# A change to a kernel

A Trainium2 kernel in Tile. Each change is traced through the code before it is run; then its result is given, and at the end why.

## The inputs

From the reference program:

~~~python
D_MODEL = 1024
BATCH = 1
SEQ = 512
DEPTH = 2
CHUNK = 64
Q_BLOCK = 128
PLE_DIM = 256
RMS_EPS = 1e-6
SB_HEADS = 8
SB_HEAD_DIM = 64
SB_WIDTH = SB_HEADS * SB_HEAD_DIM
DA_HEADS = 4
DA_HEAD_DIM = 64
DA_V_DIM = 2 * DA_HEAD_DIM
DA_QK_WIDTH = DA_HEADS * 2 * DA_HEAD_DIM
DA_WIDTH = DA_HEADS * DA_V_DIM
ROPE_THETA = 500000.0
ROPE_DIM = DA_HEAD_DIM // 4
N_GROUPS = 4
EXPERTS_PER_GROUP = 8
N_EXPERTS = N_GROUPS * EXPERTS_PER_GROUP
TOP_K = 2
EXPERT_HIDDEN = 256
MOE_BLOCK = 256
IN_SIZES = (SB_WIDTH, SB_WIDTH, SB_WIDTH, DA_QK_WIDTH, DA_QK_WIDTH, DA_WIDTH, D_MODEL, D_MODEL)
IN_WIDTH = sum(IN_SIZES)
IN_OFFSETS = tuple(int(o) for o in np.cumsum(IN_SIZES)[:-1])
kernel_name = "hybrid_stickbreak_diffattn_hmoe_block"
_drawn_inputs = setup_inputs
def setup_inputs(seed: int = 0) -> dict:
    key = jax.random.key(seed)
    ks = jax.random.split(key, 26)
    D = D_MODEL
    def nrm(k, shape, scale):
        return jax.random.normal(k, shape, jnp.float32) * scale
    def gain(k, shape):
        return 1.0 + 0.02 * jax.random.normal(k, shape, jnp.float32)
    offset = jax.random.randint(ks[2], (BATCH, 1), 0, 4096, dtype=jnp.int32)
    positions = (offset + jnp.arange(SEQ, dtype=jnp.int32)[None, :]).astype(jnp.int32)
    return {
        "x": nrm(ks[0], (BATCH, SEQ, D), 1.0),
        "p": nrm(ks[1], (DEPTH, BATCH, SEQ, PLE_DIM), 1.0),
        "positions": positions,
        "g_mix": gain(ks[3], (DEPTH, D)),
        "w_in": nrm(ks[4], (DEPTH, D, IN_WIDTH), D ** -0.5),
        "lam_q1": nrm(ks[5], (DEPTH, DA_HEAD_DIM), 0.1),
        "lam_k1": nrm(ks[6], (DEPTH, DA_HEAD_DIM), 0.1),
        "lam_q2": nrm(ks[7], (DEPTH, DA_HEAD_DIM), 0.1),
        "lam_k2": nrm(ks[8], (DEPTH, DA_HEAD_DIM), 0.1),
        "g_subln": gain(ks[9], (DEPTH, DA_V_DIM)),
        "w_br_a": nrm(ks[10], (DEPTH, SB_WIDTH, D), SB_WIDTH ** -0.5),
        "w_br_b": nrm(ks[11], (DEPTH, DA_WIDTH, D), DA_WIDTH ** -0.5),
        "w_o": nrm(ks[12], (DEPTH, D, D), D ** -0.5),
        "g_ffn": gain(ks[13], (DEPTH, D)),
        "w_router_group": nrm(ks[14], (DEPTH, D, N_GROUPS), D ** -0.5),
        "b_router_group": nrm(ks[15], (DEPTH, N_GROUPS), 0.01),
        "w_router_expert": nrm(ks[16], (DEPTH, D, N_EXPERTS), D ** -0.5),
        "b_router_expert": nrm(ks[17], (DEPTH, N_EXPERTS), 0.01),
        "w_exp_gate": nrm(ks[18], (DEPTH, N_EXPERTS, D, EXPERT_HIDDEN), D ** -0.5),
        "w_exp_up": nrm(ks[19], (DEPTH, N_EXPERTS, D, EXPERT_HIDDEN), D ** -0.5),
        "w_exp_down": nrm(ks[20], (DEPTH, N_EXPERTS, EXPERT_HIDDEN, D), EXPERT_HIDDEN ** -0.5),
        "g_ple": gain(ks[21], (DEPTH, D)),
        "w_ple": nrm(ks[22], (DEPTH, PLE_DIM, D), PLE_DIM ** -0.5),
        "w_ple_gate": nrm(ks[23], (DEPTH, D, D), D ** -0.5),
        "g_final": gain(ks[24], (D,)),
    }
def setup_inputs(seed=0):
    import zlib
    import numpy as np
    out = dict(_drawn_inputs(seed))
    spreads = {}
    factors = {'b_router_group': 4.077, 'g_ple': 15.944, 'g_final': 8.113, 'b_router_expert': 2.849}
    for name, (base, spread) in spreads.items():
        noise = np.random.default_rng([zlib.crc32(name.encode()), seed]).standard_normal(out[name].shape)
        drawn = base * np.exp(spread * noise) if base else spread * noise
        out[name] = __import__('jax').numpy.asarray(drawn.astype(out[name].dtype))
    for name, factor in factors.items():
        out[name] = (out[name] * factor).astype(out[name].dtype)
    return out
~~~

## The kernel

This version passes the check below. Parts that the changes do not touch are left out, as marked.

~~~python
import math
from contextlib import ExitStack
import numpy as np
import concourse.bass as bass
import concourse.tile as tile
from concourse import mybir
from concourse.bass import ds
from concourse._compat import with_exitstack
F32 = mybir.dt.float32
F32R = mybir.dt.float32r
BF = mybir.dt.bfloat16
I32 = mybir.dt.int32
AF = mybir.ActivationFunctionType
OP = mybir.AluOpType
AX = mybir.AxisListType
PSUM = bass.MemoryType.PSUM
DRAM = bass.MemoryType.DRAM
L = 2
S = 512
D = 1024
NT = S // 128
KT = D // 128
EPS = 1e-6
NG = 4
# ... lines 25 to 46 stand in the diff
    return r
class Pair:
    def __init__(self, hi, lo):
        self.hi, self.lo = hi, lo
    def __getitem__(self, key):
        return Pair(self.hi[key], self.lo[key])
@with_exitstack
def trunk(ctx: ExitStack, tc: tile.TileContext, a, out):
    nc = tc.nc
    const = ctx.enter_context(tc.tile_pool(name="const", bufs=1))
    base = -(-nc.sbuf_base // 64) * 64
    nc.alloc_sbuf_tensor("arena", [128, 19 * 2048], F32, align_bytes=64)
    taken = [0]
    ps = ctx.enter_context(tc.tile_pool(name="ps", bufs=1, space=PSUM))
# ... lines 61 to 67 stand in the diff
        taken[0] += 1
        return nc.alloc_sbuf_tensor_at(f"{name}{taken[0]}", shape, dt, offset=base + int(i * 8192)).ap()
    def place(i):
# ... lines 71 to 73 left out
    def slot(i, shape, dt, name):
        if i == 20:
            return places[0].tile(shape, dt, name=name, tag="s20", bufs=1)
        return at(place(i), shape, dt, name)
    def p_proj():
        return ps.tile([128, 512], F32, name="proj", tag="proj", bufs=2)
    def p_z():
        return ps.tile([128, 512], F32, name="z", tag="z", bufs=4)
    def p_av():
        return ps.tile([128, 512], F32, name="av", tag="av", bufs=2)
    def mm3(o, lhs, rhs, start, stop, **kw):
        nc.tensor.matmul(o, lhs.hi, rhs.hi, start=start, stop=False, **kw)
        nc.tensor.matmul(o, lhs.hi, rhs.lo, start=False, stop=False, **kw)
        return nc.tensor.matmul(o, lhs.lo, rhs.hi, start=False, stop=stop, **kw)
# ... lines 88 to 90 left out
    def warm(n):
        p = p_z()
        for i in range(n):
            last = nc.tensor.matmul(p, onesb, onesb[:, None, :].to_broadcast([128, 4, 128]), start=True, stop=True)
        return last
    def f(ap):
        return ap.bitcast(F32)
    split_lo = [None]
    def split(src, dst, scale=None, eng=nc.vector):
        if scale is None:
            r = nc.scalar.activation(dst.hi, src, AF.Copy)
            split_lo[0] = eng.tensor_tensor(dst.lo, src, f(dst.hi), op=OP.subtract)
        else:
            r = nc.scalar.activation(dst.hi, src, AF.Copy, scale=scale)
            nc.vector.scalar_tensor_tensor(dst.lo, src, scale, f(dst.hi), op0=OP.mult, op1=OP.subtract)
        return r
    def sigmoid(dst, src):
        nc.scalar.activation(dst, src, AF.Abs)
        nc.scalar.activation(dst, dst, AF.Exp, scale=-1.0)
        nc.scalar.activation(dst, dst, AF.Ln, bias=1.0)
        nc.vector.scalar_tensor_tensor(dst, src, 0.0, dst, op0=OP.min, op1=OP.subtract)
        return nc.scalar.activation(dst, dst, AF.Exp)
    nc.scalar.preload_act_table_set("natural_log_exp_and_others")
    tmpc = ExitStack()
    temp = tmpc.enter_context(tc.tile_pool(name="temp", bufs=1, side="right"))
    ident = const.tile([128, 128], F32, name="ident")
    nc.vector.memset(ident, 0.0)
    nc.gpsimd.affine_select(ident, ident, pattern=[[1, 128]], compare_op=OP.not_equal, fill=1.0,
                            base=0, channel_multiplier=-1)
    identb = const.tile([128, 128], BF, name="identb")
    nc.vector.tensor_copy(identb, ident)
    scr = temp.tile([128, 128], F32, name="scr")
    nc.vector.memset(scr, -1.0)
    negones = const.tile([128, 128], F32R, name="negones")
    nc.vector.tensor_copy(negones, scr)
    scr2 = temp.tile([128, 128], F32, name="scr2")
    nc.gpsimd.affine_select(scr2, scr, pattern=[[-1, 128]], compare_op=OP.is_ge, fill=0.0,
                            base=0, channel_multiplier=1)
    negtri = const.tile([128, 128], F32R, name="negtri")
# ... lines 130 to 132 left out
    onesb = const.tile([128, 128], BF, name="onesb")
    nc.vector.memset(onesb, 1.0)
    later = temp.tile([128, 128], F32, name="later")
    nc.gpsimd.affine_select(later, ones, pattern=[[1, 128]], compare_op=OP.is_gt, fill=0.0,
# ... lines 137 to 149 stand in the diff
    nc.vector.memset(qrow, 0.0)
    nc.vector.memset(qrow[0:1, :64], 1.0)
    krow = const.tile([128, 128], BF, name="krow")
    nc.vector.memset(krow, 0.0)
    nc.vector.memset(krow[0:1, 64:], NEG)
    zrow = const.tile([1, NT * (NG + NE)], BF, name="zrow")
    nc.vector.memset(zrow, 0.0)
    mhalf = const.tile([128, 1], F32, name="mhalf")
    nc.vector.memset(mhalf, -0.5)
    epsc = const.tile([128, 1], F32, name="epsc")
    nc.vector.memset(epsc, EPS)
# ... lines 161 to 175 stand in the diff
    rb = const.tile([128, L, NG + NE], F32, name="rb")
    gb = const.tile([128, D], F32, name="gb")
    gcol = const.tile([128, 2, KT], F32, name="gcol")
    rs = const.tile([128, NT], F32, name="rs")
    cos = const.tile([128, NT, 8], F32, name="cos")
    sin = const.tile([128, NT, 8], F32, name="sin")
    def rotary(temp, after):
        posi = temp.tile([128, NT], I32, name="posi")
        nc.sync.dma_start(posi, a["pos"])
        with tc.issue_after(after.ins):
# ... lines 186 to 223 left out
        nc.vector.tensor_reduce(lsum, lprod, axis=AX.X, op=OP.add)
# ... lines 225 to 230 left out
    npool = ctx.enter_context(tc.tile_pool(name="norm", bufs=1))
    normed = [None]
    def norm(src, gain):
        pool = npool
        ss = pool.tile([128, 1], F32, name="ss", tag="ss", bufs=4)
        xs = pool.tile([128, D], F32, name="xs", tag="xs", bufs=2)
        nc.scalar.activation(xs, src, AF.Square, accum_out=ss)
# ... lines 238 to 249 left out
    class Halves:
        def __init__(self, s, name):
            self.t = [Pair(slot(s[h], [128, 4, 512], F32R, f"{name}h{h}"),
                           slot(s[2 + h], [128, 4, 512], F32R, f"{name}l{h}")) for h in range(2)]
# ... lines 254 to 259 left out
        def __init__(self, srcs, raws, his=(7, 8), pieces=1, first=(), eng=nc.vector, pool=(), depth=None, quick=()):
            self.pool, self.pooled = pool, None
            self.eng = eng
            self.first = first
            self.srcs, self.raw, self.low, self.done, self.i = srcs, {}, {}, {}, 0
            self.raws, self.his, self.pieces = raws, his, pieces
            self.depth = depth or len(raws)
            self.quick = quick
            self.nsplit = 0
        def load(self, i, eng=nc.sync, parts=1):
            if i < len(self.srcs) and i not in self.raw:
                src, shape = self.srcs[i][:2]
                s = self.raws[i % len(self.raws)]
                self.raw[i] = slot(s, list(shape), F32, "raw")
                self.low[i] = None if s == 20 else slot(s, list(shape), F32R, "wlo")
                for c in range(parts):
                    n = shape[1] // parts
                    self.loaded = eng.dma_start(self.raw[i][:, c * n:(c + 1) * n], src[:, c * n:(c + 1) * n])
                if len(self.srcs[i]) > 2 and self.srcs[i][2] is not None:
                    gain = self.srcs[i][2][:, :, None].to_broadcast(list(shape))
                    nc.gpsimd.tensor_tensor(self.raw[i], self.raw[i], gain, op=OP.mult)
# ... lines 281 to 285 left out
        def split(self, i, part=None, one=None):
# ... lines 287 to 332 left out
        def get(self, ahead=1):
            self.i += 1
            for j in range(ahead + 1):
                self.split(self.i - 1 + j)
            return self.done[self.i - 1]
        def ahead(self, less=0, split=False):
            if split:
                for j in range(len(self.his) - less):
                    self.split(self.i + j)
            for i in range(self.i, min(self.i + self.depth, len(self.srcs))):
                s = [self.raws[j % len(self.raws)] for j in range(i + 1)]
                if s[-1] in s[self.i - less:-1]:
                    break
                self.load(i)
    streams = [Stream([(a["win"][l, c], (128, KT, 256)) for c in range(20)]
                      + [(a["wo"][l, c], (128, KT, 256)) for c in range(4)], (5, 4, 9), pieces=2, first=(17, 15), eng=nc.gpsimd, quick=((8,0),(8,1),(9,0)))
               for l in range(L)]
    for l in range(L):
# ... lines 351 to 353 left out
        ws2 = Stream([(a["wple"][l], (128, 2, D))] + [(a["wpg"][l, c], std, gcol[:, 1]) for c in range(4)], (10, 6, 4, 9), pieces=4, first=(5,))
        if l == 0:
# ... lines 356 to 358 left out
            wk = first.enter_context(tc.tile_pool(name="first", bufs=1))
# ... lines 360 to 370 left out
        wk = work.enter_context(tc.tile_pool(name=f"att{l}", bufs=1))
# ... lines 372 to 395 left out
            def __init__(self, i, kl):
                u = slot(17 + i % 2, [128, 4, 512], F32R, "qk")
                self.q, self.k, self.kl = (u[:, 0], u[:, 1]), (u[:, 2], u[:, 3]), kl
# ... lines 399 to 565 left out
        for h in range(4):
            av = p_av()
            es = [da_scores(qk, 0), da_scores(qk, 1)]
# ... lines 569 to 594 left out
        wk = work.enter_context(tc.tile_pool(name=f"mrg{l}", bufs=1))
# ... lines 596 to 598 left out
        for dt in range(KT):
            w = ws1.get()
            sg = npool.tile([128, 2, 512], F32, name="sg", tag="xs", bufs=2)
            sg = [sg[:, 0], sg[:, 1]]
# ... lines 603 to 607 left out
            for j, (yT, nm) in enumerate(((yaT, "bra"), (ybT, "brb"))):
                raw = wk.tile([128, 4, 128], F32, name="brw", tag="brw", bufs=3)
# ... lines 610 to 613 left out
                p = p_av()
                mm(p, lambda k: br[:, k], lambda k: yT[:, k], 4)
                nc.vector.tensor_tensor(sg[j], sg[j], p, op=OP.mult)
            nc.vector.tensor_tensor(sg[0], sg[0], sg[1], op=OP.add)
            split(sg[0], mT[dt // 4][:, dt % 4])
        x = [slot(13 + h, [128, 2, D], F32, f"x{h}") for h in range(2)]
# ... lines 620 to 625 left out
        nc.vector.tensor_tensor(rw, rw, gcol[:, 0, :, None].to_broadcast([128, KT, NG + NE]), op=OP.mult)
        work.close()
        work = ctx.enter_context(ExitStack())
        keep = work.enter_context(tc.tile_pool(name=f"moe{l}", bufs=1))
# ... lines 630 to 649 stand in the diff
            eq = wk.tile(shape, F32, name=f"{nm}{t0}")
            nc.vector.tensor_tensor(eq, src, m[:, :, :, None].to_broadcast(shape), op=OP.is_equal)
            eqf = eq.rearrange("p t g e -> p (t g) e")
            io = iota32[:, None, :n].to_broadcast([128, shape[1] * groups, n])
            nc.vector.scalar_tensor_tensor(eqf, eqf, -99.0, io, op0=OP.mult, op1=OP.add)
            mi = wk.tile(shape[:3], F32, name=f"{nm}i{t0}")
            nc.vector.tensor_reduce(mi, eq, axis=AX.X, op=OP.min)
            nc.vector.tensor_tensor(oh, eq, mi[:, :, :, None].to_broadcast(shape), op=OP.is_equal)
        last_place = [None]
        def route(t0, t1):
            ts = slice(t0, t1)
            n = t1 - t0
            wide = [128, n, NG, EG]
            el = lg[:, ts, NG:].rearrange("p t (g e) -> p t g e", g=NG)
            oh = [wk.tile(wide, F32, name=f"oh{i}{t0}") for i in range(2)]
            first_max(el, top[:, 0, ts], oh[0], t0, t1, NG, EG, "ra")
            first_max(lg[:, ts, None, :NG], gmx[:, ts, None], goh[:, ts, None], t0, t1, 1, NG, "rg")
            e2 = wk.tile(wide, F32, name=f"rest{t0}")
            flat = "p t g e -> p t (g e)"
            nc.vector.scalar_tensor_tensor(e2.rearrange(flat), oh[0].rearrange(flat), NEG, lg[:, ts, NG:],
                                           op0=OP.mult, op1=OP.add)
            first_max(e2, top[:, 1, ts], oh[1], t0, t1, NG, EG, "rb")
# ... lines 672 to 695 stand in the diff
        ssq = wk.tile([128, NT, 3], F32, name="ssq")
        xs, spare = {}, None
        def part(t, i, cols=None):
            c0, n = cols or PARTS[i]
            xc = x[:, t][:, c0 * 256:(c0 + n) * 256]
            junk = wk.tile([128, 512], F32, name="junk", tag="junk", bufs=1)[:, :n * 256]
            nc.scalar.activation(junk, xc, AF.Square, accum_out=ssq[:, t, i:i + 1])
            first = 0 if spare else 1
            if i == first:
                xs[t] = (spare or npool).tile([128, D], F32, name="xs", tag="xs", bufs=4 if spare else 2)
            if i >= first:
                cs = slice(0 if i == first else c0 * 256, (c0 + n) * 256)
                nc.gpsimd.tensor_tensor(xs[t][:, cs], x[:, t][:, cs], gb[:, cs], op=OP.mult)
        def rstd(t):
            ss = wk.tile([128, 1], F32, name="ss", tag="ss", bufs=2)
            nc.vector.tensor_reduce(ss, ssq[:, t], axis=AX.X, op=OP.add)
# ... lines 712 to 715 left out
        def turned(t, i):
            c0, n = PARTS[i]
            pt = p_z()[:, :n * 256]
# ... lines 719 to 731 left out
        for half in range(2):
            ws = [ws1.get(), ws1.get(0)]
            for cc, t in PAIRED if half else [(c, t) for c in range(2) for t in range(NT)]:
# ... lines 735 to 743 left out
                if untold:
                    unsummed.append(turned(*untold.pop(0)))
                if c:
                    part(t, c - 1)
                if c < 3:
                    if c:
                        untold.append((t, c - 1))
# ... lines 751 to 753 left out
                while unsummed:
                    logits(*unsummed.pop(0))
                last_logits = logits(*turned(t, c - 1))
# ... lines 757 to 763 stand in the diff
                if t:
                    route(0 if t == 1 else t, t + 1)
        low.close()
        xgs = work.enter_context(tc.tile_pool(name=f"rows{l}", bufs=1, side="right"))
        places[0] = xgs
        ring = [gb] + [npool.tile([128, D], F32, name="ring", tag="xs", bufs=2) for i in range(2)]
        turns = [0]
# ... lines 771 to 798 stand in the diff
        nc.scalar.activation(gx, gx, AF.Exp)
        gp = wt("gp", [128, NT])
        nc.vector.tensor_reduce(gp, gx, axis=AX.X, op=OP.add)
        dm = wt("dm", [128, NT, NG])
        nc.vector.tensor_tensor(dm, top[:, 1], top[:, 0], op=OP.subtract)
        nc.vector.tensor_tensor(dm, dm, goh, op=OP.mult)
        m2 = wt("m2", [128, NT])
        nc.vector.tensor_reduce(m2, dm, axis=AX.X, op=OP.add)
        nc.scalar.activation(m2, m2, AF.Exp)
        m1 = wt("m1", [128, NT])
        nc.vector.tensor_scalar(m1, m2, 1.0, None, op0=OP.add)
        nc.vector.tensor_tensor(gp, gp, m1, op=OP.mult)
# ... lines 811 to 884 stand in the diff
                wa = wk.tile([128, 4, 512], F32, name="fwa")
# ... lines 886 to 892 stand in the diff
                nc.vector.tensor_scalar(cnt, cnt, 1.0, None, op0=OP.add)
                for t in range(NT):
                    tl = ring[1]
                    nc.sync.dma_start(tl, td[t * 128:(t + 1) * 128, :])
                    tT = ring[2].rearrange("p (k n) -> p k n", k=KT)
                    for h, p in transposed(tl):
                        nc.vector.tensor_copy(tT[:, 4 * h:4 * h + 4], p)
                    col = wk.tile([128, NE], F32, name="col")
                    nc.vector.tensor_tensor(col, ovg[:, t], oh, op=OP.mult)
                    cs = wk.tile([128, 1], F32, name="cs")
                    nc.vector.tensor_reduce(cs, col, axis=AX.X, op=OP.add)
# ... lines 904 to 910 stand in the diff
                        nc.tensor.transpose(pt[:, c * 128:(c + 1) * 128], sg[:, c * 128:(c + 1) * 128], ident)
                    nc.scalar.activation(hid, pt[:, :256].rearrange("p (c n) -> p c n", c=2), AF.Copy)
                    for h in range(2):
                        py = p_av()
                        for c in range(2):
                            nc.tensor.matmul(py, hid[:, c], wd[:, c, h * 512:(h + 1) * 512], start=c == 0, stop=c == 1)
                        xc = x[:, t][:, h * 512:(h + 1) * 512]
                        nc.vector.scalar_tensor_tensor(xc, py, cs, xc, op0=OP.mult, op1=OP.add)
# ... lines 919 to 1004 stand in the diff
        for t in range(NT):
            p = p_z()
            for k in range(2):
# ... lines 1008 to 1036 stand in the diff
            r = rs[:, t:t + 1]
            nc.scalar.activation(r, ss, AF.Ln, scale=1.0 / D, bias=epsc[:, 0:1])
            nc.scalar.activation(r, r, AF.Exp, scale=-0.5)
# ... lines 1040 to 1047 stand in the diff
        work = ctx.enter_context(ExitStack())
        wk = work.enter_context(tc.tile_pool(name=f"ple{l}", bufs=1))
        ssq = wk.tile([128, NT, 3], F32, name="ssq2")
        nc.vector.memset(ssq, 0.0)
        xs, spare = {}, wk
        for half in range(2):
            ws = [ws2.get(), ws2.get(0)]
            if half:
                if l + 1 < L:
                    odd[0] = not odd[0]
                    for i in range(2):
                        streams[l + 1].split(i)
                    odd[0] = not odd[0]
            banks = {}
            for cc, t in PAIRED:
# ... lines 1063 to 1079 left out
                    s = wk.tile([128, 512], F32, name="ps", tag="ps", bufs=3)[:, :n]
# ... lines 1081 to 1091 left out
                if c == 3:
                    r = rstd(t)
                    rows = slice(t * 128, (t + 1) * 128)
# ... lines 1095 to 1108 left out
class XTile:
    def __init__(self, halves):
        self.h = halves
# ... lines 1112 to 1114 left out
def _layout(i):
# ... lines 1116 to 1127 left out
    wgu = np.concatenate([wg, wu], 3).reshape(L, NE, 2, 4, 128, 2 * HID).transpose(0, 1, 2, 4, 3, 5)
    wdn = np.asarray(i["w_exp_down"]).reshape(L, NE, 2, 128, D).transpose(0, 1, 3, 2, 4)
# ... lines 1130 to 1168 left out
~~~

## The check

Each version is built for the chip and then run in the instruction-level simulator with its race detector on. The run must end, and the outputs must be finite and agree with the reference within bounds. A version can fail by a data race, a semaphore race, a deadlock, NaN or inf, wrong values, a read of memory that it has not written, or a refusal by the build. The simulator fills memory that was never written with NaN and refuses most reads of bytes that still belong to an earlier tile. Tile gives a tile its slot at its first write; tiles of one tag take their slots in the order in which the code first writes them, while other ready work may be reordered; a deadlock over slots is found when the kernel is built.

## Change 1, to the kernel above

~~~diff
--- before.py
+++ after.py
@@ -25,22 +25,22 @@
 EG = 8
 NE = NG * EG
 HID = 256
-CAP = 112
+CAP = 64
 NP = NE // 2
-BIG = 1024.0
+BIG = 2048.0
 NEG = -1e30
 INV_FREQ = [1.0, 0.1939227432012558, 0.03760603070259094, 0.007292664609849453,
             0.0014142135623842478, 0.00027424818836152554, 5.3182957344688475e-05,
             1.0313385246263351e-05]
 PAIRED = [(0, 0), (0, 1), (1, 0), (1, 1), (0, 2), (1, 2), (0, 3), (1, 3)]
 PARTS = [(0, 2), (2, 1), (3, 1)]
-EXPERT_SLOTS = [0, 1, 2, 3, 11, 12, 15, 16, 10, 6, 5, 4, 17, 20, 18, 9]
-def parted(i):
-    return i % 2 == 1 and i != 3
-def expert_slots():
+EXPERT_SLOTS = [0, 1, 2, 3, 15, 16, 11, 12, 10, 6, 17, 18, 5, 4, 9, 7, 8, 20]
+LAST_FREE = {10, 6, 4, 9, 5, 7, 8, 11, 12}
+SPILL_AT = 8
+def expert_slots(n):
     q, r = list(EXPERT_SLOTS), []
-    for k in range(3 * NE):
-        s = next(s for s in q if s != 20 or k % 3 == 1 and k >= 13 and not parted((k - 4) // 3))
+    for k in range(n):
+        s = next(s for s in q if k < n - 18 or s not in LAST_FREE)
         q.remove(s)
         q.append(s)
         r.append(s)
@@ -61,7 +61,7 @@
     dram = ctx.enter_context(tc.tile_pool(name="dram", bufs=1, space=DRAM))
     td = dram.tile([S, D], F32, name="td")
     xd = dram.tile([S, D], F32, name="xd")
-    ybuf = dram.tile([NP * CAP, D], F32, name="ybuf")
+    ybuf = dram.tile([2 * S, D], F32, name="ybuf")
     odd = [False]
     places = [None]
     def at(i, shape, dt, name):
@@ -137,13 +137,6 @@
                             base=0, channel_multiplier=-1)
     laterb = const.tile([128, 128], BF, name="laterb")
     nc.vector.tensor_copy(laterb, later)
-    nonesb = const.tile([128, 128], BF, name="nonesb")
-    nc.vector.memset(nonesb, -1.0)
-    nlaterb = const.tile([128, 128], BF, name="nlaterb")
-    nc.vector.tensor_scalar(nlaterb, later, -1.0, None, op0=OP.mult)
-    lastrow = const.tile([1, NE], BF, name="lastrow")
-    nc.vector.memset(lastrow, 0.0)
-    nc.vector.memset(lastrow[:, NP:], float(CAP - 1))
     maskb = const.tile([128, 128], BF, name="maskb")
     nc.vector.tensor_scalar(maskb, later, -1.0, -NEG, op0=OP.add, op1=OP.mult)
     qrow = const.tile([128, 128], BF, name="qrow")
@@ -161,15 +154,11 @@
     iota32 = const.tile([128, NE], F32, name="iota32")
     nc.gpsimd.iota(iota32, pattern=[[1, NE]], base=0, channel_multiplier=0,
                    allow_small_or_imprecise_dtypes=True)
-    iotac = const.tile([128, NP], F32, name="iotac")
-    nc.vector.tensor_scalar(iotac, iota32[:, :NP], float(CAP), None, op0=OP.mult)
-    rown = const.tile([128, 1], F32, name="rown")
-    nc.gpsimd.iota(rown, pattern=[[1, 1]], base=0, channel_multiplier=1, allow_small_or_imprecise_dtypes=True)
     iotarow = const.tile([128, CAP], F32, name="iotarow")
     nc.gpsimd.iota(iotarow, pattern=[[1, CAP]], base=0, channel_multiplier=0,
                    allow_small_or_imprecise_dtypes=True)
-    tokm = const.tile([128, NT], F32, name="tokm")
-    nc.gpsimd.iota(tokm, pattern=[[128, NT]], base=-int(BIG), channel_multiplier=1,
+    tokm = const.tile([128, 2, NT], F32, name="tokm")
+    nc.gpsimd.iota(tokm, pattern=[[S, 2], [128, NT]], base=-int(BIG), channel_multiplier=1,
                    allow_small_or_imprecise_dtypes=True)
     sub = const.tile([128, L], F32, name="sub")
     rw = const.tile([128, KT, NG + NE], F32, name="rw")
@@ -630,20 +619,20 @@
         routing = ctx.enter_context(ExitStack())
         wk = routing.enter_context(tc.tile_pool(name=f"route{l}", bufs=1))
         def wt(name, shape, dt=F32):
-            return (keep if name in ("idx", "slots", "gm2", "cint", "fo", "rt", "gate", "cnts", "own", "fop") else wk).tile(shape, dt, name=name)
+            return (keep if name in ("idx", "dst", "gm2", "cint", "fo", "rt", "gate", "cnts", "spl", "spi", "one64") else wk).tile(shape, dt, name=name)
         lg = wt("lg", [128, NT, NG + NE])
         gmx = wt("gmx", [128, NT])
         top = wt("top", [128, 2, NT, NG])
         goh = wt("goh", [128, NT, NG])
         fo = wt("fo", [128, 2, NT, NE], BF)
-        fop = wt("fop", [128, 2, NT, NP], BF)
-        tok = wt("tok", [128, 2, NT, NP], F32R)
+        fob = wt("fob", [128, NT, NE], BF)
+        tok = wt("tok", [128, 2, NT, NE])
         tmp = wt("tmp", [128, 2, NT, NE])
         rt = wt("rt", [128, 2, NT])
-        oc = wt("oc", [128, 2, NT, CAP], F32R)
+        oc = wt("oc", [128, 2, NT, CAP])
         pr = ps.tile([128, 512], F32, name="rank", tag="av", bufs=2)
         rk = pr[:, :(NT + 1) * NE].rearrange("p (t e) -> p t e", e=NE)
-        pi = ps.tile([128, 512], F32, name="places", tag="av", bufs=2)[:CAP, :NP]
+        pi = ps.tile([128, 512], F32, name="places", tag="av", bufs=2)[:, :NP]
         def first_max(src, m, oh, t0, t1, groups, n, nm):
             shape = [128, t1 - t0, groups, n]
             nc.vector.tensor_reduce(m, src, axis=AX.X, op=OP.max)
@@ -672,24 +661,24 @@
             gb4 = goh[:, ts, :, None].to_broadcast(wide)
             for i in range(2):
                 nc.vector.tensor_tensor(fo[:, i, ts].rearrange("p t (g e) -> p t g e", g=NG), oh[i], gb4, op=OP.mult)
+            nc.vector.tensor_tensor(fob[:, ts], fo[:, 0, ts], fo[:, 1, ts], op=OP.add)
             for t in range(t0, t1):
-                nc.tensor.matmul(rk[:, t], onesb[0:1], lastrow, start=True, stop=False, skip_group_check=True)
-                for tt, i in [(tt, i) for tt in range(t + 1) for i in range(2)]:
-                    for b, (one_, later_) in enumerate(((onesb, laterb), (nonesb, nlaterb))):
-                        es = slice(b * NP, (b + 1) * NP)
-                        nc.tensor.matmul(rk[:, t, es], later_ if tt == t else one_, fo[:, i, tt, es], start=False,
-                                         stop=b == 1 and tt == t and i == 1, skip_group_check=True)
-            nc.vector.tensor_tensor(fop[:, :, ts], fo[:, :, ts, :NP], fo[:, :, ts, NP:], op=OP.add)
-            nc.vector.tensor_tensor(tok[:, :, ts], fop[:, :, ts],
-                                    tokm[:, None, ts, None].to_broadcast([128, 2, n, NP]), op=OP.mult)
+                for tt in range(t + 1):
+                    nc.tensor.matmul(rk[:, t], laterb if tt == t else onesb, fob[:, tt], start=tt == 0, stop=tt == t,
+                                     skip_group_check=True)
+            nc.vector.tensor_tensor(tok[:, :, ts], fo[:, :, ts],
+                                    tokm[:, :, ts, None].to_broadcast([128, 2, n, NE]), op=OP.mult)
             nc.vector.tensor_tensor(tmp[:, :, ts], fo[:, :, ts], rk[:, None, ts].to_broadcast([128, 2, n, NE]), op=OP.mult)
             nc.vector.tensor_reduce(rt[:, :, ts], tmp[:, :, ts], axis=AX.X, op=OP.add)
             nc.vector.tensor_tensor(oc[:, :, ts], iotarow[:, None, None, :].to_broadcast([128, 2, n, CAP]),
                                     rt[:, :, ts, None].to_broadcast([128, 2, n, CAP]), op=OP.is_equal)
             for t in range(t0, t1):
                 for i in range(2):
-                    last_place[0] = nc.tensor.matmul(pi, oc[:, i, t], tok[:, i, t], start=i + t == 0,
-                                                     stop=i == 1 and t == NT - 1)
+                    for b in range(2):
+                        last_place[0] = nc.tensor.matmul(pi[b * CAP:(b + 1) * CAP], oc[:, i, t],
+                                                         tok[:, i, t, b * NP:(b + 1) * NP], start=i + t == 0,
+                                                         stop=i == 1 and t == NT - 1, tile_position=(0, b * CAP),
+                                                         skip_group_check=True)
         plog = p_z()[:, :NT * (NG + NE)]
         nc.tensor.matmul(plog, zrow[:, :128], zrow, start=True, stop=False, skip_group_check=True)
         plog = plog.rearrange("p (t e) -> p t e", t=NT)
@@ -757,7 +746,7 @@
                 r = rstd(t)
                 last_act = nc.scalar.activation(xs[t], xs[t], AF.Copy, scale=r)
                 nc.vector.scalar_tensor_tensor(lg[:, t], plog[:, t], r, rb[:, l], op0=OP.mult, op1=OP.add)
-                last_td = nc.sync.dma_start(td[t * 128:(t + 1) * 128, :], xs[t])
+                last_td = nc.scalar.dma_start(td[t * 128:(t + 1) * 128, :], xs[t])
                 if t == NT - 1:
                     with tc.issue_after(last_logits.ins):
                         warm(12)
@@ -771,28 +760,50 @@
         def row_place():
             turns[0] += 1
             return ring[(turns[0] - 1) % 4]
-        idx = wt("idx", [CAP, NP], I32)
-        nc.vector.tensor_scalar(idx, pi, BIG, 0.0, op0=OP.add, op1=OP.max)
+        def rows(dst, place, gone):
+            pf = keep.tile(list(place.shape), F32, name="pf")
+            nc.vector.tensor_scalar(pf, place, BIG, 0.0, op0=OP.add, op1=OP.max)
+            nc.vector.tensor_copy(dst, pf)
+            ge = keep.tile(list(place.shape), F32, name="ge")
+            nc.vector.tensor_scalar(ge, pf, float(S), -float(S), op0=OP.is_ge, op1=OP.mult)
+            nc.vector.tensor_tensor(gone, pf, ge, op=OP.add)
+        idx = wt("idx", [128, NP], I32)
+        dst = wt("dst", [128, NP], I32)
+        rows(dst, pi, idx)
         with tc.issue_after(last_place[0].ins):
             for t in range(NT):
-                for i in range(2):
-                    nc.tensor.matmul(rk[:, NT], onesb, fo[:, i, t], start=t + i == 0, stop=t + i == NT)
+                nc.tensor.matmul(rk[:, NT], onesb, fob[:, t], start=t == 0, stop=t == NT - 1)
         with tc.issue_after(last_place[0].ins):
             warm(16)
-        cnts = wt("cnts", [128, 2, NP])
-        nc.vector.tensor_copy(cnts, rk[:, NT].rearrange("p (b n) -> p b n", b=2))
-        both = wt("both", [128, NP])
-        nc.vector.tensor_tensor(both, cnts[:, 0], cnts[:, 1], op=OP.add)
-        cmax = wt("cmax", [128, 1])
-        nc.vector.tensor_reduce(cmax, both, axis=AX.X, op=OP.max)
+        cnts = wt("cnts", [128, NE])
+        nc.vector.tensor_copy(cnts, rk[:, NT])
+        cm = wt("cm", [128, 2])
+        nc.vector.tensor_reduce(cm[:, 0:1], cnts, axis=AX.X, op=OP.max)
+        spl = wt("spl", [128, NE])
+        nc.vector.tensor_scalar(spl, cnts, cm[:, 0:1], None, op0=OP.is_equal)
+        nc.vector.scalar_tensor_tensor(spl, spl, -99.0, iota32, op0=OP.mult, op1=OP.add)
+        sid = wt("sid", [128, 1])
+        nc.vector.tensor_reduce(sid, spl, axis=AX.X, op=OP.min)
+        nc.vector.tensor_scalar(spl, spl, sid, None, op0=OP.is_equal)
+        rest = wt("rest", [128, NE])
+        nc.vector.scalar_tensor_tensor(rest, spl, -BIG, cnts, op0=OP.mult, op1=OP.add)
+        nc.vector.tensor_reduce(cm[:, 1:2], rest, axis=AX.X, op=OP.max)
         cint = wt("cint", [128, 1], I32)
-        counted = nc.vector.tensor_copy(cint, cmax)
+        nc.vector.scalar_tensor_tensor(cint, cm[:, 0:1], -float(CAP), cm[:, 1:2], op0=OP.add, op1=OP.max)
+        spi = wt("spi", [128, 1], I32)
+        nc.vector.tensor_scalar(spi, sid, 99.0, None, op0=OP.add)
         def fetch(e):
             g = row_place()
             gi = nc.gpsimd.indirect_dma_start(
-                out=g[:CAP], out_offset=None, in_=td,
-                in_offset=bass.IndirectOffsetOnAxis(ap=idx[:, e:e + 1], axis=0), bounds_check=S - 1, oob_is_err=False)
+                out=g[:len_of(e)], out_offset=None, in_=td,
+                in_offset=bass.IndirectOffsetOnAxis(ap=where_of(e, idx), axis=0), bounds_check=S - 1, oob_is_err=False)
             return g, gi
+        units = list(range(SPILL_AT)) + [None] + list(range(SPILL_AT, NP))
+        sidx = [None, None]
+        def len_of(e):
+            return CAP if e is None else 128
+        def where_of(e, ix):
+            return (sidx[ix is dst][:, 0:1]) if e is None else ix[:, e:e + 1]
         gs = [fetch(0)]
         gx = wt("gx", [128, NT, NG])
         nc.vector.tensor_tensor(gx, lg[:, :, :NG], gmx[:, :, None].to_broadcast([128, NT, NG]), op=OP.subtract)
@@ -811,74 +822,89 @@
         gate = wt("gate", [128, 2, NT])
         nc.vector.reciprocal(gate[:, 0], gp)
         nc.vector.tensor_tensor(gate[:, 1], gate[:, 0], m2, op=OP.mult)
-        def down_hi():
-            return xgs.tile([128, 2, D], F32R, name="dhi", tag="dhi", bufs=1)
-        order = []
-        experts = [j + b * NP for j in range(NP) for b in range(2)]
-        for i in range(NE + 1):
-            if i < NE:
-                order += [(a["wgu"][l, experts[i], h], (128, 4, 512)) for h in range(2)]
-            if i:
-                order.append((a["wdn"][l, experts[i - 1]], (128, 2, D), None) + ((down_hi,) if parted(i - 1) else ()))
-        we = Stream(order, expert_slots(), pieces=2, depth=len(EXPERT_SLOTS))
-        for i in range(13):
-            we.load(i)
-        with tc.issue_after(last_td.ins):
-            we.load(14)
-        with tc.issue_after(gs[0][1].ins):
-            we.load(15, nc.gpsimd)
-        one = keep.tile([128, 1], F32, name="one")
-        nc.vector.memset(one, 1.0)
-        with tc.issue_after(last_act.ins):
+        def flat(src):
+            return src.rearrange("o p k n -> (o p) k n")
+        spill = [None]
+        def sides(u):
+            return [(None, 0)] if u is None else [(u, 0), (u + NP, CAP)]
+        def chunk(e, part):
+            if e is None:
+                return flat(a["wdn"][l, ds(spill[0], 1)]) if part == 2 else flat(a["wgu"][l, ds(spill[0], 1), part])
+            return a["wdn"][l, e] if part == 2 else a["wgu"][l, e, part]
+        class Chunks:
+            def __init__(self):
+                self.order, self.i, self.n = [], 0, 0
+                for k in range(len(units) + 1):
+                    if k < len(units):
+                        self.order += [(e, h) for h in range(2) for e, _ in sides(units[k])]
+                    if k:
+                        self.order += [(e, 2) for e, _ in sides(units[k - 1])]
+                self.slots = expert_slots(len(self.order))
+                self.tiles = []
+            def load(self, eng=nc.sync):
+                e, part = self.order[self.n]
+                w = slot(self.slots[self.n], [128, 2, D] if part == 2 else [128, 4, 512], F32, "raw")
+                self.loaded = eng.dma_start(w, chunk(e, part))
+                self.tiles.append(w)
+                self.n += 1
+            def ahead(self):
+                while self.n < len(self.order) and self.slots[self.n] not in self.slots[self.i:self.n]:
+                    if self.order[self.n][0] is None and spill[0] is None:
+                        break
+                    self.load()
+            def get(self):
+                self.i += 1
+                return self.tiles[self.i - 1]
+        we = Chunks()
+        we.ahead()
+        def spilled(pool):
+            pl = pool.tile([128, 2 * NT, NE], F32, name="pl")
+            nc.vector.tensor_tensor(pl, fo.rearrange("p i t n -> p (i t) n"),
+                                    spl[:, None, :].to_broadcast([128, 2 * NT, NE]), op=OP.mult)
+            sp = pool.tile([128, 2, NT], F32, name="sp")
+            nc.vector.tensor_reduce(sp.rearrange("p i t -> p (i t)"), pl, axis=AX.X, op=OP.add)
+            nc.vector.scalar_tensor_tensor(sp, rt, 2.0 * CAP, sp, op0=OP.is_lt, op1=OP.mult)
+            bad = pool.tile([128, 2, NT], F32, name="bad")
+            nc.vector.tensor_scalar(bad, rt, float(CAP), None, op0=OP.is_ge)
+            nc.vector.tensor_tensor(sp, sp, bad, op=OP.mult)
+            nc.vector.tensor_tensor(bad, bad, sp, op=OP.subtract)
+            return sp, bad
+        def after():
+            sp, bad = spilled(keep)
+            nc.vector.tensor_scalar(bad, bad, -1.0, 1.0, op0=OP.mult, op1=OP.add)
+            nc.vector.tensor_tensor(gm2, gate, bad, op=OP.mult)
+            nc.vector.scalar_tensor_tensor(sp, rt, -float(CAP - 1), sp, op0=OP.add, op1=OP.mult)
+            nc.vector.tensor_scalar(sp, sp, -1.0, None, op0=OP.add)
+            os = keep.tile([128, 2, NT, CAP], F32, name="os")
+            nc.vector.tensor_tensor(os, iotarow[:, None, None, :].to_broadcast([128, 2, NT, CAP]),
+                                    sp[:, :, :, None].to_broadcast([128, 2, NT, CAP]), op=OP.is_equal)
+            p = p_av()[:CAP, 0:1]
+            for t in range(NT):
+                for i in range(2):
+                    nc.tensor.matmul(p, os[:, i, t], tokm[:, i, t:t + 1], start=i + t == 0, stop=i + t == NT)
             for i in range(2):
-                we.split(i, "hi")
-        def unfit(pool, dst):
-            bound = pool.tile([128, 2, NP], F32, name="bound")
-            nc.vector.tensor_scalar(bound[:, 0], cnts[:, 1], -1.0, float(CAP), op0=OP.mult, op1=OP.add)
-            nc.vector.tensor_copy(bound[:, 1], cnts[:, 0])
-            lim = pool.tile([128, 2, 2, NT], F32, name="lim")
-            for k in range(2):
-                pl = pool.tile([128, 2 * NT, NP], F32, name="pl")
-                nc.vector.tensor_tensor(pl, fop.rearrange("p i t n -> p (i t) n"),
-                                        bound[:, k, None, :].to_broadcast([128, 2 * NT, NP]), op=OP.mult)
-                nc.vector.tensor_reduce(lim[:, k].rearrange("p i t -> p (i t)"), pl, axis=AX.X, op=OP.add)
-            nc.vector.tensor_tensor(dst, rt, lim[:, 0], op=OP.is_ge)
-            nc.vector.tensor_tensor(lim[:, 1], rt, lim[:, 1], op=OP.is_lt)
-            nc.vector.tensor_tensor(dst, dst, lim[:, 1], op=OP.mult)
-        def after():
-            fits = keep.tile([128, 2, NT], F32, name="fits")
-            unfit(keep, fits)
-            nc.vector.tensor_scalar(fits, fits, -1.0, 1.0, op0=OP.mult, op1=OP.add)
-            nc.vector.tensor_tensor(gm2, gate, fits, op=OP.mult)
-            ex = keep.tile([128, 2, NT], F32, name="ex")
-            pl = keep.tile([128, 2 * NT, NP], F32, name="pl")
-            nc.vector.tensor_tensor(pl, fop.rearrange("p i t n -> p (i t) n"),
-                                    iotac[:, None, :].to_broadcast([128, 2 * NT, NP]), op=OP.mult)
-            nc.vector.tensor_reduce(ex.rearrange("p i t -> p (i t)"), pl, axis=AX.X, op=OP.add)
-            nc.vector.tensor_tensor(ex, rt, ex, op=OP.add)
-            nc.vector.tensor_tensor(slots, ex, fits, op=OP.mult)
+                sidx[i] = keep.tile([CAP, 1], I32, name=f"sidx{i}")
+            rows(sidx[1], p, sidx[0])
         gm2 = wt("gm2", [128, 2, NT])
-        slots = wt("slots", [128, 2, NT], I32)
-        own = wt("own", [128, 2, NP])
-        for b, op in enumerate((OP.is_gt, OP.is_le)):
-            nc.vector.tensor_scalar(own[:, b], cnts[:, 0], rown, None, op0=op)
         routing.close()
-        def act(wk, p, n, mine=1.0, bufs=2):
+        def act(wk, p, n, bufs=2):
             sg = wk.tile([128, HID], F32, name="sgm", tag="sgm", bufs=bufs)[:n]
-            last_exp = sigmoid(sg, p[:, :HID])
+            sigmoid(sg, p[:, :HID])
             nc.vector.tensor_tensor(sg, sg, p[:, :HID], op=OP.mult)
-            return sg, (last_exp, nc.vector.scalar_tensor_tensor(sg, sg, mine, p[:, HID:], op0=OP.mult, op1=OP.mult))
+            nc.vector.tensor_tensor(sg, sg, p[:, HID:], op=OP.mult)
+            return sg
         rv = nc.values_load(cint[0:1, 0:1], min_val=0, max_val=S)
         with tc.If(rv > CAP), tc.tile_pool(name=f"over{l}", bufs=1) as wk:
-            govr = wk.tile([128, 2, NT], F32, name="govr")
-            unfit(wk, govr)
+            _, govr = spilled(wk)
             nc.vector.tensor_tensor(govr, govr, gate, op=OP.mult)
+            nc.vector.memset(ring[1], 0.0)
+            for t in range(2 * NT):
+                nc.sync.dma_start(ybuf[t * 128:(t + 1) * 128, :], ring[1])
             ovg = wk.tile([128, NT, NE], F32, name="ovg")
             ov2 = wk.tile([128, NT, NE], F32, name="ov2")
             for i, o in enumerate((ovg, ov2)):
                 nc.vector.tensor_tensor(o, fo[:, i], govr[:, i, :, None].to_broadcast([128, NT, NE]), op=OP.mult)
             nc.vector.tensor_tensor(ovg, ovg, ov2, op=OP.add)
-            nc.vector.memset(one, 1.0)
             cnt = wk.tile([128, 1], F32, name="cnt")
             nc.vector.memset(cnt, 0.0)
             with tc.For_i(0, NE, 1) as ev:
@@ -886,7 +912,7 @@
                 nc.sync.dma_start(wa, a["wgu"][l, ds(ev, 1), 0].rearrange("o p k n -> (o p) k n"))
                 wb = slot(20, [128, 4, 512], F32, "fwb")
                 nc.sync.dma_start(wb, a["wgu"][l, ds(ev, 1), 1].rearrange("o p k n -> (o p) k n"))
-                wd = f(down_hi())
+                wd = xgs.tile([128, 2, D], F32, name="fwd", tag="dhi", bufs=1)
                 nc.sync.dma_start(wd, a["wdn"][l, ds(ev, 1)].rearrange("o p k n -> (o p) k n"))
                 oh = wk.tile([128, NE], F32, name="foh")
                 nc.vector.tensor_scalar(oh, iota32, cnt, None, op0=OP.is_equal)
@@ -904,7 +930,7 @@
                     p = p_proj()
                     for k in range(KT):
                         nc.tensor.matmul(p, tT[:, k], (wa, wb)[k // 4][:, k % 4], start=k == 0, stop=k == KT - 1)
-                    sg, _ = act(wk, p, 128, bufs=1)
+                    sg = act(wk, p, 128, bufs=1)
                     pt = p_z()
                     hid = wk.tile([128, 2, 128], F32, name="fhid")
                     for c in range(2):
@@ -919,86 +945,72 @@
         work2 = ctx.enter_context(ExitStack())
         wk = work2.enter_context(tc.tile_pool(name=f"exp{l}", bufs=1))
         ring.append(wk.tile([128, D], F32, name="ring"))
-        def turn(g):
+        def turn(g, n):
             gT = []
             for h in range(2):
-                gT.append(wk.tile([128, 2, 4, CAP], F32R, name="gT", tag="gT", bufs=3))
-                gT[h] = Pair(gT[h][:, 0], gT[h][:, 1])
-                p = p_z()
+                gT.append(wk.tile([128, 4, 128], F32, name="gT", tag="gT", bufs=4)[:, :, :n])
+                p = p_av()
                 for k in range(4):
-                    nc.tensor.transpose(p[:, k * CAP:(k + 1) * CAP], g[:CAP, (4 * h + k) * 128:(4 * h + k + 1) * 128],
-                                        ident[:CAP, :CAP])
-                split(p[:, :4 * CAP].rearrange("p (k n) -> p k n", k=4), gT[h])
+                    nc.tensor.transpose(p[:, k * n:(k + 1) * n], g[:n, (4 * h + k) * 128:(4 * h + k + 1) * 128],
+                                        ident[:n, :n])
+                src = p[:, :4 * n].rearrange("p (k n) -> p k n", k=4)
+                if h:
+                    nc.vector.tensor_copy(gT[h], src)
+                else:
+                    nc.scalar.activation(gT[h], src, AF.Copy)
             return gT
-        last_up = [None]
-        def up(gT, mine):
-            p = p_proj()[:CAP, :]
+        def up(u, gT):
+            p = p_proj()[:len_of(u), :]
             for h in range(2):
-                w = we.get()
+                ws = [we.get() for _ in sides(u)]
                 for k in range(4):
-                    last_up[0] = mm3(p, gT[h][:, k], w[:, k], h + k == 0, h + k == 4)
+                    for (_, r), w in zip(sides(u), ws):
+                        nc.tensor.matmul(p[r:r + CAP], gT[h][:, k, r:r + CAP], w[:, k], start=h + k == 0, stop=h + k == 4,
+                                         tile_position=(0, r), skip_group_check=True)
                 we.ahead()
-            with tc.high_priority():
-                return act(wk, p, CAP, mine)
-        def finish(j, b, sg, py):
-            w = we.get()
+            return act(wk, p, len_of(u))
+        def finish(u, sg):
+            n = len_of(u)
+            ws = [we.get() for _ in sides(u)]
             pt = p_z()
             for c in range(2):
-                nc.tensor.transpose(pt[:, c * CAP:(c + 1) * CAP], sg[:, c * 128:(c + 1) * 128], ident[:CAP, :CAP])
-            pt = pt[:, :2 * CAP].rearrange("p (c n) -> p c n", c=2)
-            hid = wk.tile([128, 2, 2, CAP], F32R, name="hid", tag="hid", bufs=1)
-            if isinstance(w, Pair):
-                hid = Pair(hid[:, 0], hid[:, 1])
-                split(pt, hid)
-            else:
-                hid = f(hid[:, 0])
-                nc.scalar.activation(hid, pt, AF.Copy)
-            y = row_place()[:CAP] if b else None
-            done = []
+                nc.tensor.transpose(pt[:, c * n:(c + 1) * n], sg[:, c * 128:(c + 1) * 128], ident[:n, :n])
+            hid = wk.tile([128, 2, 128], F32, name="hid", tag="hid", bufs=2)[:, :, :n]
+            nc.scalar.activation(hid, pt[:, :2 * n].rearrange("p (c n) -> p c n", c=2), AF.Copy)
+            y = row_place()[:n]
             for h in range(2):
+                py = p_z()[:n, :]
                 for c in range(2):
-                    part = nc.tensor.matmul if not isinstance(w, Pair) else mm3
-                    part(py[h], hid[:, c], w[:, c, h * 512:(h + 1) * 512], start=b + c == 0, stop=b + c == 2,
-                         skip_group_check=True)
-                if b and h:
-                    done.append(nc.vector.tensor_copy(y[:, 512:], py[h]))
-                elif b:
-                    done.append(nc.scalar.activation(y[:, :512], py[h], AF.Copy))
+                    for (_, r), w in zip(sides(u), ws):
+                        nc.tensor.matmul(py[r:r + CAP], hid[:, c, r:r + CAP], w[:, c, h * 512:(h + 1) * 512], start=c == 0,
+                                         stop=c == 1, tile_position=(0, r), skip_group_check=True)
+                if h:
+                    nc.vector.tensor_copy(y[:, 512:], py)
+                else:
+                    nc.scalar.activation(y[:, :512], py, AF.Copy)
             we.ahead()
-            if b:
-                nc.scalar.dma_start(ybuf[j * CAP:(j + 1) * CAP, :], y)
-            return done
-        we.split(0, "lo", one)
-        gs.append(fetch(1))
-        with tc.issue_after(gs[1][1].ins):
-            we.split(1, "lo")
-        we.load(13)
-        curT, last = turn(gs[0][0]), None
-        for i in range(NE):
-            j, b = divmod(i, 2)
-            if i == 1:
-                after()
-            if b == 0 and j + 2 < NP:
-                gs.append(fetch(j + 2))
-            if b and j + 1 < NP:
-                with tc.issue_after(last_up[0].ins) if i == 1 else ExitStack():
-                    nxtT = turn(gs[j + 1][0])
-            if i == NE - 2:
+            return nc.gpsimd.indirect_dma_start(
+                out=ybuf, out_offset=bass.IndirectOffsetOnAxis(ap=where_of(u, dst), axis=0), in_=y, in_offset=None,
+                bounds_check=2 * S - 1, oob_is_err=False)
+        after()
+        spill[0] = nc.values_load(spi[0:1, 0:1], engines=(mybir.EngineType.SP,), min_val=0, max_val=NE - 1)
+        gs.append(fetch(units[1]))
+        curT, last = turn(gs[0][0], 128), None
+        for i, u in enumerate(units):
+            if i + 2 < len(units):
+                gs.append(fetch(units[i + 2]))
+            if i + 1 < len(units):
+                nxtT = turn(gs[i + 1][0], len_of(units[i + 1]))
+            if i == len(units) - 1:
                 praw = row_place().rearrange("p (t n) -> p t n", t=NT)
-                with tc.issue_after(we.loaded.ins):
-                    nc.sync.dma_start(praw, a["p"][l])
-            before = i and acted
-            sg, acted = up(curT, own[:CAP, b, j:j + 1])
+                nc.sync.dma_start(praw, a["p"][l])
+            sg = up(u, curT)
             if last:
                 finish(*last)
-            py = last[3] if b else [p_z()[:CAP, :] for h in range(2)]
-            last = (j, b, sg, py)
-            if b:
-                curT = nxtT
-        done = finish(*last)
-        with tc.issue_after(we.loaded.ins), tc.issue_after((we.pooled or gs[-1][1]).ins):
-            for i in range(4):
-                ws2.load(i)
+            last, curT = (u, sg), nxtT
+        finish(*last)
+        for i in range(4):
+            ws2.load(i)
         work2.close()
         pT = xgs.tile([128, 2, 2, 512], F32R, name="pT", tag="dhi", bufs=1)
         pT = Pair(pT[:, 0], pT[:, 1])
@@ -1008,29 +1020,22 @@
                 nc.tensor.transpose(p[:, k * 128:(k + 1) * 128], praw[:, t, k * 128:(k + 1) * 128], ident)
             ts = slice(t * 128, (t + 1) * 128)
             split(p[:, :256].rearrange("p (k n) -> p k n", k=2), pT[:, :, ts])
-        with tc.issue_after(before[0].ins), tc.issue_after(before[1].ins):
-            wp = ws2.get(0)
-        with tc.issue_after(done[0].ins), tc.issue_after(done[1].ins):
-            ws2.split(1)
+        wp = ws2.get(0)
+        ws2.split(1)
         pp = [slot(11 + h, [128, 2, D], F32, f"pp{h}") for h in range(2)]
         for t in range(NT):
             for h in range(2):
                 p = p_proj()
                 mm(p, lambda k: pT[:, k, t * 128:(t + 1) * 128], lambda k: wp[:, k, h * 512:(h + 1) * 512], 2)
                 nc.scalar.activation(pp[t // 2][:, t % 2, h * 512:(h + 1) * 512], p, AF.Copy)
-        with tc.issue_after(done[0].ins), tc.issue_after(done[1].ins):
-            ws2.ahead(0, True)
+        ws2.ahead(0, True)
         nc.sync.dma_start(gb, a["gains"][3 * l + 3])
         gT = Halves([15, 16, 17, 18], "gT")
         for t in range(NT):
             ygs = slot(t, [128, 2, D], F32, "yg")
+            got = nc.sync.dma_start(ygs, ybuf.rearrange("(i t p) d -> t p i d", i=2, p=128)[t])
             for i in range(2):
-                yg = ygs[:, i]
-                got = nc.gpsimd.indirect_dma_start(
-                    out=yg, out_offset=None, in_=ybuf,
-                    in_offset=bass.IndirectOffsetOnAxis(ap=slots[:, i, t:t + 1], axis=0),
-                    bounds_check=NP * CAP - 1, oob_is_err=False)
-                nc.vector.scalar_tensor_tensor(x[:, t], yg, gm2[:, i, t:t + 1], x[:, t], op0=OP.mult, op1=OP.add)
+                nc.vector.scalar_tensor_tensor(x[:, t], ygs[:, i], gm2[:, i, t:t + 1], x[:, t], op0=OP.mult, op1=OP.add)
             xs = npool.tile([128, D], F32, name="xs", tag="xs", bufs=2)
             ss = npool.tile([128, 1], F32, name="ss", tag="ss", bufs=4)
             nc.scalar.activation(xs, x[:, t], AF.Square, accum_out=ss)
@@ -1040,8 +1045,7 @@
             turn_in(x[:, t], gT, t)
         if l + 1 < L:
             odd[0] = not odd[0]
-            with tc.issue_after(got.ins):
-                streams[l + 1].load(0, nc.gpsimd)
+            streams[l + 1].load(0, nc.gpsimd)
             odd[0] = not odd[0]
         work2.close()
         work.close()
~~~

### Trace

1. Hunks, in the diff's order.
- Constants: `CAP` 112→64, `BIG` 1024→2048, a new 18-entry `EXPERT_SLOTS` ending in 20, `LAST_FREE`, and `expert_slots(n)`.
- DRAM `ybuf`: [1792, D] → [1024, D].
- Const tiles: some dropped; `tokm` becomes [128, 2, NT].
- Routing: `fob` added, `fop` gone, `tok`/`oc` F32, `pi` now 128 partitions built from two 64-column tiles.
- `td` store moves to the ACT queue.
- `rows`, `idx`, `dst`, counts, `spl`, `sid`, `cint`, `spi`, `fetch`, `units`.
- `Stream` replaced by `Chunks` for expert weights, with `we.ahead()`; `spilled`, `after`, `act`.
- Overflow `If`: zeroes `ybuf`; `wd` under tag `dhi`; the unchanged `wb = slot(20, ...)` stands inside.
- Expert loop: `turn`, `up`, `finish` with paired experts, scatter into `ybuf`, `praw`.
- Tail: plain read of `ybuf`, fewer ordering hints.

2. Ranks. `rk[:, t]` accumulates `laterb`/`onesb` against `fob` for tt = 0..t, with `start=tt == 0`. At t=0 there is one matmul, start and stop; at t=3 there are four. Each `rk[:, t]` group finishes before the next starts, so a later start clearing written bits hurts no open group. The operand `fob` is written just above under the same `ts`. This closes.

3. Place lists. `pi[b*64:(b+1)*64]` has two groups open in one bank. Does one start clear the other? The Trainium skill's PSUM page confines the clear to the quadrants written: 0–63 belongs to b=0 and 64–127 to b=1. They are disjoint. The output start partition, 0 or 64, equals the column tile position. This closes.

4. Values. A filled place holds `t + 512*i - 2048`; adding 2048 gives 0..1023 for `dst`. `gone` subtracts 512 where the value is at least 512, giving the token row. An empty place gives 2048 for `dst` (bound 1023, skipped) and 1536 for `idx` (bound 511, skipped). The former `BIG` of 1024 would have met the range of `dst` only at its edge; 2048 is clear. This closes.

5. Coverage of `ybuf`. `cint` is max(largest−64, second largest). If it is at most 64, every rank below 64 is handled by the pairs, and ranks 64..127 of the largest expert by the spill unit, so all 1024 rows are scattered. Otherwise the `If` zeroes all eight 128-row blocks first. Every row read later is written. Spill place: `(rt-63)*sp - 1` is rt−64 or −1, which matches `iotarow` 0..63 or nothing. This closes.

6. Chunk order. For unit k the order is (e, part 0) for both sides, then part 1 for both, then part 2 of unit k−1. `up` takes `ws` per h, and `finish(*last)` follows `up`. Indices 0–3 are unit 0; 4–7 unit 1; 8–9 the down weights of unit 0; 10–13 unit 2; 14–15 the down weights of unit 1; 16–19 unit 3. Length is 33 × 3 = 99. Consumption matches.

7. Slots. For k=0..17, `k < n - 18` means k < 81, so the first entry of `q` is always taken and rotated to the end. The result is the list itself: k=13 gives 4, k=16 gives 8, k=17 gives **20**. From k=81 only slots outside `LAST_FREE` are used, which frees those in it for `ws2` and `pp`.

8. Which chunks does the early `we.ahead()` load? `self.i` is 0. The loop runs while `self.slots[self.n] not in self.slots[self.i:self.n]`. The first 18 slots are all different, so n runs from 0 to 17 inclusive; at n=18 slot 0 repeats and it stops. The break for `None` concerns unit 8, far later. Chunk 17, which is (19, part 0), is therefore written before `rv = nc.values_load(...)`.

9. Slot 20 is not an arena address: `return places[0].tile(shape, dt, name=name, tag="s20", bufs=1)`. `places[0] = xgs` was set earlier. Chunk 17's DMA is the first write of the tile and takes the only slot of the tag.

10. Inside the `If`, in the `For_i`, stands `wb = slot(20, [128, 4, 512], F32, "fwb")` followed by a `dma_start` into it. That is a second tile of tag `s20`. Its first write needs chunk 17's tile released, and the release depends on all of that tile's accessors.

11. Who reads chunk 17? `up(3, ...)`, at h=0, its second side, as `w` in `nc.tensor.matmul(p[r:r + CAP], gT[h][...], w[:, k], ...)`. The call stands after the `If`. Could the scheduler lift these matmuls above the `If`? Their `gT` comes from `gs[3]`, which `fetch(units[3])` puts in `row_place()`. Turns: unit 0 takes ring[0], unit 1 ring[1], unit 2 ring[2], unit 3 ring[3]. ring[3] belongs to pool `exp{l}`, opened after pool `over{l}` closes. Also, the `If` body writes ring[1] (`nc.vector.memset(ring[1], 0.0)`) and ring[2], which the fetches for units 1 and 2 overwrite afterwards. The `proj` accumulators (two buffers) are likewise written in order, with the `If` body's `p = p_proj()` ahead of `up`.

12. Does the branch not being taken save it? The slot is assigned when the kernel is built, and the `If` is scheduled as one unit, whether or not `rv > CAP` holds at run time. So the `fwb` write waits for chunk 17's release, chunk 17's release waits for `up(3)`, and `up(3)` waits for the `If`. That is a cycle.

13. Comparison with the removed code, as a check on this. Old `EXPERT_SLOTS[13]` was 20. The old preload was `for i in range(13): we.load(i)`, then `we.load(14)` and `we.load(15, ...)`, while `we.load(13)` came after the `If`, beside `gs.append(fetch(1))`. Chunk 13 was the one skipped, and it was the slot-20 one. The new preload has no such gap.

14. Tag `dhi`: the body's `fwd` is its first tile in this layer and the later one is `pT`; no chunk uses it. No second cycle.

15. Ring end. At i=16, `praw` is turn 33, so ring[0], `gb`. It outlives `work2.close()`, and `gb` is reloaded only after the transposes of `praw`. `finish` for units 15 and 16 takes ring[1] and ring[2]. This closes.

16. Empty gather rows: 128 rows rather than 112 may be stale. Rings 0–2 hold earlier full-height data; ring[3] is new in its pool, and what the simulator counts for skipped rows there is not settled by the printed lines. It would in any case come only at run time.

17. Build legality: `cint` and `spi` are I32 outputs of VectorE from SBUF inputs; the transposes take `ident[:n, :n]` with n 64 or 128; `sidx` is chosen by `ix is dst`. No refusal stands out.

18. Weighing: the circular wait on the one `s20` buffer does not depend on data or on which ready work goes first, and it is met while the kernel is built, ahead of any stale row. The forecast is a deadlock found at scheduling, caused by chunk 17 being loaded before the overflow block that needs the same single buffer.

Verdict before the run: it deadlocks (chance of passing: 4 in 100).

### Result

The version deadlocked.

~~~text
DeadlockException: Deadlock detected!
Tile fwb_4901 (needed by I-4857, BassTileConditionalBlock from kernel.py::897) is waiting for a slot of tag 's20' of pool 'rows0' (bufs=1); all of that tag's slots are held by raw_4839.
If the tiles on a line above must be live at the same time, raise bufs= for their tag or give some of them another tag.
  line 1169, in kernel: with tile.TileContext(nc) as tc:
~~~

## Trying a fix

Steps 8 to 12 found it. The message's `fwb_4901` is the overflow body's `wb`, and `raw_4839` is chunk 17, loaded by the early `we.ahead()` and holding the one `s20` buffer of `rows0`. A repair must put that first write after the `If`, leaving the other seventeen preloads early.

~~~diff
--- before.py
+++ after.py
@@ -857,5 +857,6 @@
                 return self.tiles[self.i - 1]
         we = Chunks()
-        we.ahead()
+        for i in range(EXPERT_SLOTS.index(20)):
+            we.load()
         def spilled(pool):
             pl = pool.tile([128, 2 * NT, NE], F32, name="pl")
@@ -994,4 +995,5 @@
                 bounds_check=2 * S - 1, oob_is_err=False)
         after()
+        we.ahead()
         spill[0] = nc.values_load(spi[0:1, 0:1], engines=(mybir.EngineType.SP,), min_val=0, max_val=NE - 1)
         gs.append(fetch(units[1]))
~~~

Index 20 stands at place 17, so chunks 0 to 16 load early and `fwb` takes `s20` first. The new `we.ahead()` then loads chunk 17 alone, since chunk 18 repeats slot 0. Order and consumption of chunks stay the same, and no space is added. What remains is what the deadlock hid: stale rows of the gathers, the scatters into one `ybuf`, and the paired column tiles. A pass is more likely than not. Chance of passing: 66 in 100.

The patched version passed the check.

The patched version passes, so the run confirms the cycle over `s20` is gone; it was not run on a chip. The patch cures the fault itself: chunk 17 is now loaded after the overflow block, and seventeen preloads stay early. The word "must" before the patch is too strong: as the message says, a second buffer for `s20`, or another tag for one of the two tiles, would break the cycle too, if the space allows it. The run does not show which scheduling order would appear with other slot lists.

## Why change 1 failed

The rule is that a tile holds its buffer until all its accessors are done, and an `If` is scheduled as one discrete unit. A tile with a use that must wait for the block may not hold the last buffer of a tag in which the block writes a tile of its own. Before the change the hand-written preload protected this: it skipped index 13, the slot-20 chunk, and loaded it after the `If`.

On a chip. The build stops while the instructions are being ordered, so no program exists and nothing reaches a chip.

The trace in hindsight. Steps 7 to 12 decided it.

Step 2 is loose where it says that `fob` is written just above under the same `ts`: in `route(2, 3)` and `route(3, 4)` the matmuls also read columns of `fob` that earlier calls of `route` wrote. Its conclusion stands.

Step 4 is loose where it says the former `BIG` "would have met the range of `dst` only at its edge": with 1024 an empty place gives `dst` 1024, one past its bound of 1023, and `idx` 1024 − 512 = 512, one past its bound of 511, so both would be skipped. The value lies just outside both ranges.

Step 16's doubt about stale rows in ring[3] is not settled by the failure; the patched version keeps those lines and passes the check. The step sets only ring[3] apart, but ring[1] and ring[2] are new tiles of tag `xs` as well, so the same doubt held for them.

To carry over. When a preload is rewritten, list every slot it takes before a conditional block, and check that no tag in which the block itself writes a new tile has all its buffers held by tiles with a use that must wait for the block.
